# A change to a kernel

A Trainium2 kernel in raw Bass. Each change is traced through the code before it is run; then its result is given, and at the end why.

## The inputs

From the reference program:

~~~python
D_MODEL = 1024
BATCH = 1
SEQ = 256
DEPTH = 2
N_MEM = 256
EPS = 1e-6
CONV_W = 512
CONV_K = 31
POOL_W = 512
POOL_GROUPS = 4
POOL_GW = POOL_W // POOL_GROUPS
POOL_WINDOWS = (2, 4, 8, 16)
MLSTM_W = 1024
MLSTM_HEADS = 4
MLSTM_DH = MLSTM_W // MLSTM_HEADS
MLSTM_CONV_K = 4
MLSTM_CHUNK = 64
N_BRANCH = 3
IN_COLS = 2 * CONV_W + POOL_W + 4 * MLSTM_W + 2 * MLSTM_HEADS + N_BRANCH * D_MODEL
XA_HEADS = 4
XA_DH = D_MODEL // XA_HEADS
D_FF = 2816
N_EXPERTS = 8
TOP_K = 2
D_FF_EXPERT = 3584
MOE_BLOCK = 128
N_DENSE = (DEPTH + 1) // 2
N_MOE = DEPTH // 2
kernel_name = "hybrid_conv_pool_mlstm_xattn_moe"
~~~

The reference program's inputs, by name, type and shape:

~~~text
x: float32 [1, 256, 1024]
mem: float32 [1, 256, 1024]
mem_norm_g: float32 [1024]
norm_mix_g: float32 [2, 1024]
w_in: float32 [2, 1024, 8712]
b_in: float32 [2, 8712]
conv_dw_w: float32 [2, 31, 512]
conv_dw_b: float32 [2, 512]
conv_ln_g: float32 [2, 512]
conv_ln_b: float32 [2, 512]
w_conv_out: float32 [2, 512, 1024]
pool_w: float32 [2, 4, 128, 128]
pool_scale: float32 [2, 512]
w_pool_out: float32 [2, 512, 1024]
mlstm_conv_w: float32 [2, 4, 2048]
mlstm_conv_b: float32 [2, 2048]
mlstm_norm_g: float32 [2, 1024]
w_mlstm_out: float32 [2, 1024, 1024]
w_out: float32 [2, 1024, 1024]
norm_xattn_g: float32 [2, 1024]
xa_wq: float32 [2, 1024, 1024]
xa_wk: float32 [2, 1024, 1024]
xa_wv: float32 [2, 1024, 1024]
xa_wo: float32 [2, 1024, 1024]
norm_ffn_g: float32 [2, 1024]
ffn_w1: float32 [1, 1024, 2816]
ffn_w3: float32 [1, 1024, 2816]
ffn_w2: float32 [1, 2816, 1024]
router_w: float32 [1, 1024, 8]
moe_w1: float32 [1, 8, 1024, 3584]
moe_w3: float32 [1, 8, 1024, 3584]
moe_w2: float32 [1, 8, 3584, 1024]
final_norm_g: float32 [1024]
~~~

## The kernel

This version passes the check below. Parts that the changes do not touch are left out, as marked.

~~~python
from contextlib import ExitStack
import concourse.bass as bass
from concourse import mybir
F32 = mybir.dt.float32
F32R = mybir.dt.float32r
I32 = mybir.dt.int32
ALU = mybir.AluOpType
ACT = mybir.ActivationFunctionType
AX = mybir.AxisListType.X
P = 128
T = 256
TT = T // P
D = 1024
KB = D // P
# ... lines 15 to 21 left out
HEADS = 4
# ... lines 23 to 26 left out
C_A, C_B, C_POOL, C_Q, C_K, C_V, C_Z, C_I, C_F, C_G = 0, 512, 1024, 1536, 2560, 3584, 4608, 5632, 5636, 5640
CH = 2048
RAW = 3
SPL = 3
# ... lines 31 to 43 left out
N_FFG = D_FF // T
# ... lines 45 to 52 left out
NGE = D_FFE // FG
N_EXP = 6 * NGE
ERAW = 6
SLOTS = 128
N_OVER = (2 * T - 1) // (SLOTS + 1)
NBLK = NE + N_OVER
XW = NBLK + 1
def expert_chunks():
    seq = []
    for g in range(NGE):
        seq += [("w1", g, 0), ("w1", g, 1), ("w3", g, 0), ("w3", g, 1)]
        if g:
            seq += [("w2", g - 1, 0), ("w2", g - 1, 1)]
    return seq + [("w2", NGE - 1, 0), ("w2", NGE - 1, 1)]
ESEQ = expert_chunks()
SUMS_AT = 4 * ERAW
X_BANKS = (7, 2)
X_BANKS_ALONE = (7, 6)
TURN_LAST = ("w2", NGE - 2, 0)
POST_FIRST = (("w3", NGE - 1, 1), TURN_LAST)
ROWS_AT = ESEQ.index(("w1", 3, 0))
assert len(ESEQ) == N_EXP and N_EXP % ERAW == 0 and N_EXP % SPL == 0
E_AT = {key: m for m, key in enumerate(ESEQ)}
def bank_plan():
    steps = []
    for c, (kind, i) in enumerate(MIX):
        steps.append((("chunk", c), 2 if kind in ("pw", "wp", "wc") else 1))
    plan, last, n = {}, [None] * 4, 0
    for key, count in steps:
        plan[key] = []
        for part in range(count):
            plan[key].append((n % 4, last[n % 4]))
            last[n % 4] = (key, part)
            n += 1
    return plan
SCORES = (11, 15, 19, 23)
HIDDEN_STD = SCORES[-1] + 3
GATE_ROWS = AT["q", 0]
HIDDEN_T = AT["wp", 1]
HIDDEN_BANK = 4
HIDDEN_SPLIT = AT["gc", 1]
LN_MEAN, LN_VAR = AT["wm", 1], AT["wm", 3]
# ... lines 95 to 100 stand in the diff
    count = {2: 3, 3: 3, 5: 3, 7: 3, 9: 3, 11: 3, 13: 4, 15: 4, 19: 4, 20: 4, 21: 3, 22: 1, 23: 3, 24: 3, 25: 2, 26: 2, 27: 2, 28: 2, 29: 3,
             31: 3, 32: 4}
    todo = [(0, k) for k in range(6)]
    for k in range(CONV_K):
        todo += [(1, k)] + ([(0, k + 6)] if k + 6 < CONV_K else [])
    plan = {}
    for j, n in count.items():
        plan[j], todo = todo[:n], todo[n:]
    assert not todo
    return plan
TAPS = tap_plan()
HALF = T
class Signal:
    def __init__(self, ctx, nc, name, mixer, ffn=0, before=0):
        self.sem = ctx.enter_context(nc.semaphore(name))
        self.before, self.mixer, self.layer = before, mixer, mixer + ffn
    def at(self, layer, n):
        return layer * self.layer + (self.before + n)
    @property
    def moe(self):
        return self.before + self.layer + self.mixer
class Chain:
    def __init__(self, eng, sem, per_layer):
        self.eng, self.sem, self.per_layer, self.base, self.n = eng, sem, per_layer, 0, 0
    def did(self, ins):
        ins.then_inc(self.sem, 1)
        self.n += 1
        return self.n
    def need(self, n):
        self.eng.wait_ge(self.sem, self.base + n)
    def link(self, ins):
        self.need(self.did(ins))
def trunk(nc, w, out):
    ctx = ExitStack()
    with ctx:
        def sb(name, shape, dt=F32):
            return ctx.enter_context(nc.sbuf_tensor(name, shape, dt))
        def sem(name):
            return ctx.enter_context(nc.semaphore(name))
        def sig(name, mixer, ffn=0, before=0):
            return Signal(ctx, nc, name, mixer, ffn, before)
        raw = [sb(f"raw{i}", [P, CH]) for i in range(RAW)]
        w_hi = [sb(f"w_hi{i}", [P, CH], F32R) for i in range(SPL)]
        w_lo = [sb(f"w_lo{i}", [P, CH], F32R) for i in range(SPL)]
        a_hi, a_lo = sb("a_hi", [P, KB, T], F32R), sb("a_lo", [P, KB, T], F32R)
        b_pair = sb("b_pair", [P, 2, KB, T], F32R)
        b_hi, b_lo = (b_pair[:, i, :, :] for i in range(2))
        h = sb("h", [P, KB, T])
        mem_t = sb("mem_t", [P, KB, T])
        xf = sb("xf", [P, KB, T])
        q_t, k_t = sb("q_t", [P, KB, T]), sb("k_t", [P, KB, T])
        vx = sb("vx", [P, TT, HEADS, DH + 1])
        z_sig = sb("z_sig", [P, KB, T])
        u_pad = sb("u_pad", [P, CB, CONV_K - 1 + T])
        c31 = sb("c31", [P, CB, T])
        area = sb("area", [P, 2120])
        cacc = sb("cacc", [P, 4, T])
        vb_pool = sb("vb_pool", [P, D])
        sgb = sb("sgb", [P, 2, T])
        rstd = sb("rstd", [P, 2, T])
        dec = sb("dec", [P, 2, 3 * P])
        wdk = sb("wdk", [P, 2, 3 * P])
# ... lines 163 to 176 stand in the diff
        xcols = sb("xcols", [P, 4, HEADS, TT])
        eps = sb("eps", [P, 1])
        pre = area[:, 0:4 * 259].rearrange("p (c t) -> p c t", c=4)
        u_pool = area[:, 1036:1036 + NG * 271].rearrange("p (c t) -> p c t", c=NG)
        gates = area[:, 0:CH].rearrange("p (s t) -> p s t", s=8)
        pooled = vb_pool[:, :].rearrange("p (c t) -> p c t", c=NG)
        sq = cacc[:, :, :].rearrange("p (s c) t -> p s (c t)", s=2)
        def col(j, r):
            return par[:, j, r:r + 1]
        R_GATE, R_NORM, R_CB, R_LG, R_LB, R_PS, R_MB = 44, 68, 92, 96, 100, 104, 108
        R_MW, R_MG, R_MEMG = 0, 64, 72
        PAR_ROWS = (124, 124, 80)
        def flat2(t):
            return t[:, :, :].rearrange("p a b -> p (a b)")
        e_raw = [*raw, flat2(mem_t), area, flat2(xf)]
        h_tok = q_t[:, :, :].rearrange("p (t k) n -> p t (k n)", t=TT)
        y_hi_e, y_lo_e = (flat2(t)[:, 0:D] for t in (b_hi, b_lo))
        sel_t = flat2(b_hi)[:, D:D + T]
        x_rows, y_rows = flat2(h)[:, 0:D], flat2(h)[:, D:2 * D]
        slot_src = flat2(k_t)[:, 16:16 + 3 * TT].rearrange("p (t c) -> p t c", t=TT)
        gate_src, gate_col, slot_vals = slot_src[:, :, 0], flat2(k_t)[:, 8:9], flat2(k_t)[:, 40:43]
        gate_next = slot_vals[:, 0:1]
        spare_row, spare_neg, row_sum = (flat2(k_t)[:, f:f + 1] for f in (24, 32, 48))
        before = flat2(k_t)[:, D:D + P]
        iota_slot = flat2(k_t)[:, D + P:D + 2 * P]
        vflat = vx[:, :, :, :].rearrange("p a b c -> p (a b c)")
        sel = vflat[:, 0:T].rearrange("p (t s) -> p t s", t=TT)
        x_hi, x_lo = (flat2(t)[:, 0:D].rearrange("p (k s) -> p k s", k=KB) for t in (a_hi, a_lo))
        hid_e = [tuple(flat2(t)[:, D + i * FG:D + (i + 1) * FG].rearrange("p (k s) -> p k s", k=4) for t in (a_hi, a_lo)) for i in range(2)]
        act_e = [flat2(z_sig)[:, i * FG:(i + 1) * FG] for i in range(2)]
        rw = flat2(wif)[:, 0:KB * NE].rearrange("p (k e) -> p k e", k=KB)
        rt = flat2(u_pad)
        take = iter(range(0, 1144, 8))
        x_tok, mem_tok, xn_tok = (t[:, :, :].rearrange("p (t k) n -> p t (k n)", t=TT) for t in (q_t, k_t, xf))
        junk = (flat2(cacc), flat2(c31))
        g_rows, g_first = wdk[0:KB, 0, 0:P], rstd[:, 0, 0:KB]
        x_stat, m_stat = ([small[:, f + 2 * i:f + 2 * i + 2] for i in range(3)] for f in (48, 54))
        f_stat = [small[:, f:f + n] for f, n in ((52, 4), (56, 2), (58, 2), (60, 2))]
        f_junk = [vflat[:, T + i * 512:T + (i + 1) * 512] for i in range(3)] + [flat2(z_sig)[:, D:D + 512]]
        f_tile = (flat2(cacc), flat2(c31))
        r_stat = [small[:, 48 + 2 * i:50 + 2 * i] for i in range(2)]
        def table(n):
            first = next(take)
            for _ in range((n + 7) // 8 - 1):
                next(take)
            return rt[:, first:first + n]
# ... lines 223 to 235 left out
        ids = sb("ids", [1, 16], I32)
        take_row, add_row = sb("take_row", [P, 1], I32), sb("add_row", [P, 1], I32)
        h_rows = nc.dram_tensor("h_rows", (T, D), F32).ap()
        h_sums = nc.dram_tensor("h_sums", (T + SLOTS, D), F32).ap()
        ps = [ctx.enter_context(nc.psum_tensor(f"ps{i}", [P, 512], F32)) for i in range(8)]
# ... lines 241 to 250 left out
        const_done = sem("constants_done")
# ... lines 252 to 289 left out
        m_bcast = sig("max_broadcast", HEADS)
# ... lines 291 to 341 left out
        def esig(name, per_block, before=0):
# ... lines 343 to 356 left out
        def fsig(name, per_tail, before=0):
# ... lines 358 to 369 left out
        dve_chain, act_chain, pool_chain = sem("dve_chain"), sem("act_chain"), sem("pool_chain")
# ... lines 371 to 374 left out
        def chunk_source(layer, c):
# ... lines 376 to 380 left out
            first = {"cb": C_B, "ca": C_A, "q": C_Q, "k": C_K, "v": C_V, "pu": C_POOL, "z": C_Z, "ga": C_G, "gb": C_G + D, "gc": C_G + 2 * D}
            if kind in first:
                return cols("w_in", first[kind] + i * T)
# ... lines 384 to 401 left out
        def _(sp):
# ... lines 403 to 440 left out
            sp.wait_ge(const_done, CONSTS)
# ... lines 442 to 479 left out
                    sp.wait_ge(pads_done.sem, pads_done.moe)
                elif m == 5:
                    sp.wait_ge(tok_t, 8)
                src = expert_source(e, m)
                sp.dma_start(shaped(e_raw[m % ERAW], src), src).then_inc(e_landed[m % ERAW], 16)
            def expert_block(b, e):
                for m in range(SPL, N_EXP):
                    expert_load(b, m, e)
                sp.wait_ge(ids_done, 1)
                nxt = sp.value_load(ids[0:1, bass.ds(b + 1, 1)], min_val=0, max_val=NE - 1)
                for m in range(SPL):
                    expert_load(b + 1, m, nxt)
            sp.sem_inc(e_lo.sem, ERAW)
            for m in range(SPL):
                expert_load(0, m, 0)
            def store(b):
                for n in range(2):
                    c = slice(n * 512, (n + 1) * 512)
                    sp.wait_ge(f_out.sem, f_out.at(b, n + 1))
                    sp.dma_start(out[0, 0:P, c], f_tile[0][:, c]).then_inc(out_sem, 16)
                    sp.wait_ge(f_act.sem, f_act.at(b, F_STD + n + 1))
                    sp.dma_start(out[0, P:2 * P, c], f_tile[1][:, c]).then_inc(out_sem, 16)
            with sp.Fori(0, NE - 1) as b:
                expert_block(b, b)
            for m in range(SPL, N_EXP):
                expert_load(NE - 1, m, NE - 1)
                if m == SUMS_AT:
                    sp.wait_ge(added.sem, added.at(NE - 1, 0))
                    for tt in range(TT):
                        sp.dma_start(f_tile[tt], h_sums[tt * P:(tt + 1) * P, :]).then_inc(tail_in, 16)
            store(NE - 1)
            more = sp.value_load(ids[0:1, NBLK + 1:NBLK + 2], min_val=NE, max_val=NBLK)
            with sp.Fori(NE, NBLK) as b:
                with sp.If(b < more):
                    e = sp.value_load(ids[0:1, bass.ds(b, 1)], min_val=0, max_val=NE - 1)
                    for m in range(N_EXP):
                        expert_load(b, m, e)
                    store(b)
                    sp.wait_ge(out_sem, 64 * b - 64 * (NE - 2))
                    sp.sem_inc(free, 1)
            sp.wait_ge(out_sem, 64)
        @block.gpsimd
        def _(pool):
# ... lines 523 to 529 stand in the diff
            for g, win in enumerate(POOL_WINDOWS):
                for t in range(win - 1):
                    last = ch.did(pool.memset(rcnt[:, g, t:t + 1], 1.0 / (t + 1)))
# ... lines 533 to 540 stand in the diff
            pool.memset(u_pad[:, :, 0:CONV_K - 1], 0.0).then_inc(const_done, 1)
            pool.memset(vx[:, :, :, DH:DH + 1], 1.0).then_inc(const_done, 1)
            pool.memset(pre[:, :, 0:MCONV_K - 1], 0.0).then_inc(const_done, 1)
            pool.memset(u_pool[:, :, 0:15], 0.0).then_inc(pads_done.sem, 1)
            def mixer(layer):
                for hd in range(HEADS):
                    pool.wait_ge(dec_exp.sem, dec_exp.at(layer, hd + 1))
                    d = dec[:, hd % 2, :].rearrange("p (b t) -> p b t", b=3)[:, 0:3:2, :]
                    pool.affine_select(out=d, in_=d, compare_op=ALU.is_ge, fill=0.0, base=0,
                                       pattern=[[0, 2], [1, P]], channel_multiplier=-1).then_inc(dec_done.sem, 1)
                pool.wait_ge(y_done.sem, y_done.at(layer, 4))
                ch.did(pool.memset(pre[:, :, 0:MCONV_K - 1], 0.0))
                ch.need(ch.n)
                pool.memset(u_pool[:, :, 0:15], 0.0).then_inc(pads_done.sem, 1)
            for layer in range(DEPTH):
                mixer(layer)
            pool.wait_ge(xs_mul.sem, xs_mul.moe)
            ch.link(pool.memset(before, 1.0))
            pool.affine_select(out=before, in_=before, compare_op=ALU.is_gt, fill=0.0, base=0,
                               pattern=[[1, P]], channel_multiplier=-1).then_inc(e_const, 1)
            pool.iota(iota_slot, pattern=[[1, P]], base=0, channel_multiplier=0, allow_small_or_imprecise_dtypes=True).then_inc(e_const, 1)
            pool.iota(iota8, pattern=[[1, NE]], base=0, channel_multiplier=0, allow_small_or_imprecise_dtypes=True).then_inc(e_const, 1)
            pool.iota(iota8p, pattern=[[1, NE]], base=NE, channel_multiplier=0, allow_small_or_imprecise_dtypes=True).then_inc(e_const, 1)
            pool.memset(zero8, 0.0).then_inc(e_const, 1)
            pool.memset(by_block, 0.0).then_inc(e_const, 1)
            for tt in range(TT):
                pool.iota(slot_src[:, tt, 1:2], pattern=[[1, 1]], base=tt * P, channel_multiplier=1, allow_small_or_imprecise_dtypes=True).then_inc(e_const, 1)
                pool.memset(slot_src[:, tt, 2:3], 1.0).then_inc(e_const, 1)
            pool.iota(spare_row, pattern=[[1, 1]], base=T, channel_multiplier=1, allow_small_or_imprecise_dtypes=True).then_inc(e_const, 1)
            pool.iota(spare_neg, pattern=[[1, 1]], base=-T, channel_multiplier=-1, allow_small_or_imprecise_dtypes=True).then_inc(e_const, 1)
            pool.sem_inc(added.sem, 1)
            pool.wait_ge(tok_c, 8)
            pool.dma_start(h_rows.rearrange("(t p) d -> p t d", p=P), h_tok).then_inc(rows_out, 16)
            pool.wait_ge(tok_c, 10)
            pool.wait_ge(g_c, 4)
            for tt in range(TT):
                pool.dma_start(h_sums[tt * P:(tt + 1) * P, :], f_tile[tt]).then_inc(rows_out, 16)
            pool.dma_start(h_sums[T:T + SLOTS, :], f_tile[0]).then_inc(rows_out, 16)
            pool.wait_ge(rows_out, 64)
            with pool.Fori(0, NE - 1) as b:
                pool.wait_ge(rows_read.sem, rows_read.at(b + 1, 4))
                pool.sem_inc(free, 1)
# ... lines 583 to 588 left out
                pool.indirect_dma_start(out=h_sums, out_offset=bass.IndirectOffsetOnAxis(ap=add_row[:, 0:1], axis=0), in_=y_rows, in_offset=None,
                                        bounds_check=T + SLOTS - 1, compute_op=ALU.add).then_inc(y_added.sem, 16)
# ... lines 591 to 614 left out
        def as_f32(a):
            return a.bitcast(F32)
        DEN, SS, STD, RST, TMP, NMAX, XSUM, XREC = 0, 8, 16, 24, 32, 48, 50, 52
        @block.scalar
        def _(act):
# ... lines 620 to 663 left out
            def forget_rows(layer):
                act.wait_ge(if_dve.sem, if_dve.at(layer, 1))
                ch.link(act.activation(rows[:, 2, :], rows[:, 1, :], ACT.Abs))
                ch.link(act.activation(rows[:, 3, :], rows[:, 2, :], ACT.Exp, scale=-1.0))
                act.activation(rows[:, 2, :], rows[:, 3, :], ACT.Ln, bias=1.0).then_inc(if_act.sem, 1)
            def bound_row(layer):
                act.wait_ge(if_dve.sem, if_dve.at(layer, 2))
                act.activation(rows[:, 2, :], rows[:, 3, :], ACT.Exp).then_inc(if_act.sem, 1)
            def decay(layer, hd):
                act.wait_ge(m_bcast.sem, m_bcast.at(layer, hd + 1))
# ... lines 674 to 695 left out
            def x_exp(layer, hd):
# ... lines 697 to 699 left out
                for tt in range(TT):
                    ins = act.activation(z_sig[:, 2 * (hd % 2) + tt, :], ps[4 + hd % 2][:, tt * T:(tt + 1) * T], ACT.Exp,
                                         bias=xcols[:, 0, hd, tt:tt + 1], scale=DH ** -0.5, accum_out=xcols[:, 1, hd, tt:tt + 1])
                ins.then_inc(xexp.sem, 1)
            def x_copy(layer, hd):
# ... lines 705 to 708 left out
                act.activation(flat(z_sig[:, s:s + 2, :]), ps[6][:, :], ACT.Copy).then_inc(xp_c.sem, 1)
# ... lines 710 to 712 left out
            def first(layer, j):
# ... lines 714 to 728 left out
                elif kind == "z":
                    biased(layer, j, lambda n: z_sig[:, 2 * i + n, :], ACT.Sigmoid, C_Z // P + 2 * i, z_done)
# ... lines 731 to 815 left out
            def first_norm():
                act.wait_ge(const_done, 1)
# ... lines 818 to 860 left out
            def mixer(layer):
                if layer == 0:
                    first_norm()
                if layer == 0:
                    act.wait_ge(const_done, CONSTS)
# ... lines 866 to 868 left out
                if layer:
                    split(layer, SPL)
                    std(layer, 0)
                    first(layer, 0)
                    later(layer, 0)
                    norm_hi(layer, 0, a_hi)
                for c in range(SPL + layer, N_MIX + SPL):
                    first(layer, c - SPL)
# ... lines 877 to 890 left out
            def dense(layer):
                def silu(g):
# ... lines 893 to 895 left out
                    z = z_sig[:, 2 * (g % 2):2 * (g % 2) + 2, :]
                    act.activation(z, z, ACT.Silu).then_inc(ff_silu.sem, 1)
                def gated_hi(g):
                    act.wait_ge(ff_mul.sem, ff_mul.at(layer, g + 1))
                    s, d = 2 * (g % 2), 2 * (g % 4)
                    act.activation(a_hi[:, d:d + 2, :], z_sig[:, s:s + 2, :], ACT.Copy).then_inc(ff_hi.sem, 1)
# ... lines 902 to 929 left out
            def e_post(b, m, last=False):
                kind, g, i = ESEQ[m]
                if m == N_EXP - 1 and not last:
# ... lines 933 to 952 left out
                if last and (kind, g, i) == ("w3", 0, 1):
# ... lines 954 to 956 left out
                if (kind, g, i) == ("w3", 1, 1) and not last:
                    act.wait_ge(rows_read.sem, rows_read.at(b, 4))
                    act.activation(gate_col, gate_next, ACT.Copy)
                if m == E_AT["w2", NGE - 2, 1]:
                    if last:
# ... lines 962 to 964 left out
            def e_block(b, last=False):
                for t in range(SPL, N_EXP + SPL):
                    first = ESEQ[t - SPL] in POST_FIRST
                    if first:
                        e_post(b, t - SPL, last)
                    if t < N_EXP:
                        e_split(b, t)
                    if not first:
                        e_post(b, t - SPL, last)
                    if t >= N_EXP and not last:
# ... lines 975 to 1000 left out
            with act.Fori(0, NE - 1) as b:
                e_block(b)
            e_block(NE - 1, True)
            tail(NE - 1)
            act.wait_ge(ids_done, 1)
            more = act.value_load(ids[0:1, NBLK + 1:NBLK + 2], min_val=NE, max_val=NBLK)
            with act.Fori(NE, NBLK) as b:
                with act.If(b < more):
                    for m in range(SPL):
                        e_split(b, m)
                    gather_hi(b, X_BANKS_ALONE)
                    e_block(b, True)
                    tail(b)
        @block.vector
        def _(dve):
            ch = Chain(dve, dve_chain, 0)
            def lo(dst, whole, hi):
                return dve.tensor_tensor(dst, whole, as_f32(hi), ALU.subtract)
            def split(layer, c, n=CH):
                dve.wait_ge(hi_done.sem, hi_done.at(layer, c + 1))
                lo(w_lo[c % SPL][:, 0:n], raw[c % RAW][:, 0:n], w_hi[c % SPL][:, 0:n]).then_inc(lo_done.sem, 1)
            def multiplied(layer, j):
                dve.wait_ge(pe_chunk.sem, pe_chunk.at(layer, j + 1))
            def e_split(b, m):
                dve.wait_ge(e_hi.sem, e_hi.at(b, m + 1))
                lo(w_lo[m % SPL][:, :], e_raw[m % ERAW][:, 0:CH], w_hi[m % SPL][:, :]).then_inc(e_lo.sem, 1)
            def factor(layer, n):
                dve.wait_ge(std_done.sem, std_done.at(layer, n + 1))
                ch.link(dve.reciprocal(rstd[:, 1, :], rstd[:, 0, :]))
            def norm(layer, n, g_row, hi, lo_t):
                def low(j):
                    dve.wait_ge(n_hi.sem, n_hi.at(layer, 4 * n + j + 1))
                    lo(lo_t[:, 2 * j:2 * j + 2, :], xf[:, 2 * j:2 * j + 2, :], hi[:, 2 * j:2 * j + 2, :]).then_inc(n_lo.sem, 1)
                for j in range(4):
                    for k in (2 * j, 2 * j + 1):
                        ins = dve.scalar_tensor_tensor(xf[:, k, :], h[:, k, :], col(0, g_row + k), rstd[:, 1, :], ALU.mult, ALU.mult)
                    ins.then_inc(xf_done.sem, 1)
                    if j:
                        low(j - 1)
                low(3)
            def gate_scans(layer):
                dve.wait_ge(if_act.sem, if_act.at(layer, 1))
# ... lines 1043 to 1049 stand in the diff
                if j >= 2:
                    dve.wait_ge(qk_done.sem, qk_done.at(layer, j - 1))
                marks = [0, 0]
                for k in range(MCONV_K):
                    for i in range(2):
                        s, c = 2 * (j % 2) + i, 8 * (QK[j][0] == "k") + 2 * QK[j][1] + i
                        src, dst, tap = pre[:, s, k:k + T], cacc[:, s, :], col(2, R_MW + 16 * k + c)
                        if k:
                            ch.need(marks[i])
                            ins = dve.scalar_tensor_tensor(dst, src, tap, dst, ALU.mult, ALU.add)
                        else:
                            ins = dve.tensor_scalar(dst, src, tap, col(0, R_MB + c), ALU.mult, ALU.add)
                        if k == MCONV_K - 1 and i == 1:
                            ins.then_inc(qk_conv.sem, 1)
                        elif k < MCONV_K - 1:
                            marks[i] = ch.did(ins)
            def conv31(layer, j):
                for pair, k in TAPS.get(j, ()):
                    dve.wait_ge(u_done.sem, u_done.at(layer, pair + 1))
                    for c in (2 * pair, 2 * pair + 1):
                        src, dst, tap = u_pad[:, c, k:k + T], c31[:, c, :], col(1, k * CB + c)
                        if k:
                            ch.need(tap_marks[c])
                            ins = dve.scalar_tensor_tensor(dst, src, tap, dst, ALU.mult, ALU.add)
                        else:
                            ins = dve.tensor_scalar(dst, src, tap, col(0, R_CB + c), ALU.mult, ALU.add)
                        tap_marks[c] = ch.did(ins)
                        if k == CONV_K - 1 and c == CB - 1:
                            ch.need(tap_marks[c])
                            add_blocks(c31, ln_added)
            def pooling(layer):
                dve.wait_ge(pool_pre.sem, pool_pre.at(layer, 2))
                sums = pool_sums
                for g, win in enumerate(POOL_WINDOWS):
                    u = u_pool[:, g, :]
                    cur = u
                    for lev in range(g + 1):
                        sh = 1 << lev
                        nxt = sums[lev % 2]
                        ch.link(dve.tensor_tensor(nxt[:, 2 * sh - 1:271], cur[:, 2 * sh - 1:271], cur[:, sh - 1:271 - sh], ALU.add))
                        cur = nxt
                    ch.did(dve.scalar_tensor_tensor(pooled[:, g, :], cur[:, 15:271], 1.0 / win, u[:, 15:271], ALU.mult, ALU.subtract))
                    ch.link(dve.tensor_tensor(small[:, TMP:TMP + 16], cur[:, 15:31], rcnt[:, g, :], ALU.mult))
                    ins = dve.tensor_tensor(pooled[:, g, 0:16], small[:, TMP:TMP + 16], u[:, 15:31], ALU.subtract)
# ... lines 1094 to 1100 left out
            def hidden(layer, hd):
                dve.wait_ge(num_mul.sem, num_mul.at(layer, hd + 1))
                for tt in range(TT):
# ... lines 1104 to 1108 left out
                    ch.did(ins) if tt == 0 else ins.then_inc(hid_done.sem, 1)
            def merge(layer, j, n, parts):
                multiplied(layer, j)
                for i in range(parts):
# ... lines 1113 to 1117 left out
                    else:
                        ch.link(dve.tensor_tensor(g, g, bank(("chunk", j), i)[:, :], ALU.mult))
                        dve.tensor_tensor(y, y, g, ALU.add).then_inc(gate_used.sem, 1)
            def merge_conv(layer, j, i):
                for part in range(2):
# ... lines 1123 to 1129 left out
                    dve.tensor_tensor(y, y, g, ALU.add).then_inc(y_done.sem, 1)
                    if part == 0:
                        merged_lo(layer, q)
            def residual(layer, j, i, done):
                multiplied(layer, j)
                s = flat(h[:, 2 * i:2 * i + 2, :])
                dve.tensor_tensor(s, s, bank(("chunk", j))[:, :], ALU.add).then_inc(done.sem, 1)
# ... lines 1137 to 1139 left out
            def x_probs(layer, hd):
# ... lines 1141 to 1145 left out
                for tt in range(TT):
                    s = z_sig[:, 2 * (hd % 2) + tt, :]
# ... lines 1148 to 1160 left out
            def gained_lo(j):
                dve.wait_ge(n_hi.sem, n_hi.at(0, 8 + j + 1))
                for n in (2 * j, 2 * j + 1):
                    ins = dve.scalar_tensor_tensor(b_lo[:, n, :], h[:, n, :], col(0, R_NORM + 16 + n), as_f32(b_hi[:, n, :]), ALU.mult, ALU.subtract)
                ins.then_inc(n_lo.sem, 1)
            def add_squares(layer, n, j):
                dve.wait_ge(squared.sem, squared.at(layer, 4 * n + j + 1))
                s, t = flat(xf[:, 0:2, :]), flat(xf[:, 2 * j:2 * j + 2, :])
                ch.link(dve.tensor_tensor(s, s, t, ALU.add))
                if j == 3:
                    dve.tensor_tensor(xf[:, 0, :], xf[:, 0, :], xf[:, 1, :], ALU.add).then_inc(sq_add.sem, 1)
            def add_blocks(src, done):
                ch.link(dve.tensor_tensor(cacc[:, 0:2, :], src[:, 0:2, :], src[:, 2:4, :], ALU.add))
                dve.tensor_tensor(cacc[:, 0, :], cacc[:, 0, :], cacc[:, 1, :], ALU.add).then_inc(done.sem, 1)
            tap_marks = [0] * CB
            def first(layer, j):
                kind, i = MIX[j]
                if kind == "v":
# ... lines 1179 to 1181 left out
                    for tt in range(TT):
                        ins = dve.tensor_tensor(vx[:, tt, hd, 0:DH], bank(("chunk", j))[:, tt * DH:(tt + 1) * DH], vb_pool[:, hd * DH:(hd + 1) * DH], ALU.add)
# ... lines 1184 to 1188 left out
                if kind == "ca":
# ... lines 1190 to 1194 left out
                    for n in range(2):
                        src = u[:, n, :] if layer else bank(("chunk", j))[:, n * HALF:(n + 1) * HALF]
                        ins = dve.scalar_tensor_tensor(u[:, n, :], src, col(0, C_A // P + 2 * i + n), sgb[:, n, :], ALU.add, ALU.mult)
# ... lines 1198 to 1227 left out
            def later(layer, j):
# ... lines 1229 to 1231 left out
                if j == GATE_ROWS:
                    dve.wait_ge(if_mul.sem, if_mul.at(layer, 1))
                    dve.wait_ge(ifb_in.sem, ifb_in.at(layer, 32))
                    ch.did(dve.tensor_scalar(rows[:, 0, :], ps[5][0:HEADS, 0:T], if_bias[0:HEADS, :], None, ALU.add))
                    dve.tensor_scalar(rows[:, 1, :], ps[5][32:32 + HEADS, 0:T], if_bias[32:32 + HEADS, :], None, ALU.add).then_inc(if_dve.sem, 1)
# ... lines 1237 to 1258 left out
                if j == LN_MEAN:
                    dve.wait_ge(ln_sum.sem, ln_sum.at(layer, 1))
                    ch.link(dve.tensor_scalar(rstd[:, 1, :], ps[5][:, 0:T], 1.0 / CONV_W, None, ALU.mult))
                    for c in range(CB):
                        ins = dve.tensor_tensor(c31[:, c, :], c31[:, c, :], rstd[:, 1, :], ALU.subtract)
# ... lines 1264 to 1272 left out
                if j == HIDDEN_T:
                    for hd in range(HEADS):
                        dve.wait_ge(hid_t.sem, hid_t.at(layer, hd + 1))
                        for e in range(2):
                            k = 2 * hd + e
                            ins = dve.scalar_tensor_tensor(k_t[:, k, :], ps[HIDDEN_BANK + hd][:, e * HALF:(e + 1) * HALF], col(2, R_MG + k),
                                                           z_sig[:, k, :], ALU.mult, ALU.mult)
# ... lines 1280 to 1284 left out
                if j == WO0:
                    for k in range(KB):
                        dve.wait_ge(mem_hi.sem, mem_hi.at(layer, k + 1))
                        dve.scalar_tensor_tensor(b_lo[:, k, :], mem_t[:, k, :], col(2, R_MEMG + k), as_f32(b_hi[:, k, :]), ALU.mult, ALU.subtract).then_inc(mem_lo.sem, 1)
                if layer and j == XO0:
                    ch.did(dve.tensor_scalar(sel_t, h[:, 0, :], 0.0, None, ALU.mult))
                    ch.did(dve.tensor_scalar(y_hi_e, flat2(h)[:, 0:D], 0.0, None, ALU.mult))
# ... lines 1292 to 1317 left out
            def first_norm():
# ... lines 1319 to 1326 left out
                def gained(k):
                    if k % 2 == 0:
                        dve.wait_ge(n_hi.sem, k // 2 + 1)
                    ins = dve.scalar_tensor_tensor(a_lo[:, k, :], ps[k // 2][:, (k % 2) * T:(k % 2 + 1) * T], g_first[:, k:k + 1], as_f32(a_hi[:, k, :]),
                                                   ALU.mult, ALU.subtract)
# ... lines 1332 to 1346 left out
            def mixer(layer):
# ... lines 1348 to 1355 left out
                if layer:
                    split(layer, SPL)
                    factor(layer, 0)
                    first(layer, 0)
                    later(layer, 0)
                    norm(layer, 0, R_NORM, a_hi, a_lo)
                for c in range(SPL + layer, N_MIX + SPL):
                    first(layer, c - SPL)
# ... lines 1364 to 1378 left out
            def dense(layer):
                each = rstd[:, 1:2, :].broadcast_to([P, 2, T])
                def halves(dst, i):
                    for n in range(2):
                        ins = dve.tensor_reduce(dst[:, n, :], ps[2 * i + n][:, :].rearrange("p (a t) -> p t a", a=2), AX, ALU.add)
                    ins.then_inc(ff_read.sem, 1)
                def scaled(g):
# ... lines 1386 to 1388 left out
                    z = z_sig[:, 2 * (g % 2):2 * (g % 2) + 2, :]
# ... lines 1390 to 1395 left out
                def gated(g):
                    multiplied(layer, N_MIX + FF_SEQ.index(("up", g, 1)))
                    s, d = 2 * (g % 2), 2 * (g % 4)
                    z = z_sig[:, s:s + 2, :]
# ... lines 1400 to 1406 left out
                    lo(a_lo[:, d:d + 2, :], z_sig[:, s:s + 2, :], a_hi[:, d:d + 2, :]).then_inc(ff_lo.sem, 1)
# ... lines 1408 to 1419 left out
                def low(j):
                    dve.wait_ge(glu_hi.sem, glu_hi.at(1, j + 1))
                    for n in (2 * j, 2 * j + 1):
                        ins = dve.scalar_tensor_tensor(b_lo[:, n, :], h[:, n, :], col(0, R_NORM + n), as_f32(b_hi[:, n, :]), ALU.mult, ALU.subtract)
                    ins.then_inc(glu_lo.sem, 1)
                for i in range(4):
# ... lines 1426 to 1430 left out
                    dve.tensor_tensor(s, s, ps[4 + i][:, :], ALU.add).then_inc(h_ff.sem, 1)
# ... lines 1432 to 1456 left out
            def slot_rows(b, src):
# ... lines 1458 to 1460 left out
                dve.scalar_tensor_tensor(row_sum, slot_vals[:, 2:3], spare_neg, slot_vals[:, 1:2], ALU.mult, ALU.add).then_inc(rows_read.sem, 1)
                dve.wait_ge(rows_read.sem, rows_read.at(b, 2))
                dve.tensor_tensor(row_sum, row_sum, spare_row, ALU.add).then_inc(rows_read.sem, 1)
# ... lines 1464 to 1469 left out
            def e_post(b, m, last=False):
                kind, g, i = ESEQ[m]
                if m == N_EXP - 1 and not last:
# ... lines 1473 to 1475 left out
                if m == N_EXP - 1:
                    dve.wait_ge(g_copied.sem, g_copied.at(b, 1))
                    for n in range(2):
                        dve.wait_ge(ye_done.sem, ye_done.at(b, n + 1))
                        c = slice(n * 512, (n + 1) * 512)
                        dve.scalar_tensor_tensor(y_lo_e[:, c], ps[4 + n][:, :], gate_col, as_f32(y_hi_e[:, c]), ALU.mult, ALU.subtract).then_inc(y_lo_done.sem, 1)
# ... lines 1482 to 1491 left out
                if (kind, g, i) == ("w3", 1, 1) and not last:
# ... lines 1493 to 1496 left out
                if m == ROWS_AT + 1 and not last:
                    slot_rows(b + 1, ps[7][:, 0:3])
                if m == E_AT["w2", NGE - 2, 1] and not last:
                    gather_lo(b + 1, X_BANKS)
            def e_block(b, last=False):
                for t in range(SPL, N_EXP + SPL):
                    first = ESEQ[t - SPL] in POST_FIRST
                    if first:
                        e_post(b, t - SPL, last)
                    if t < N_EXP:
                        e_split(b, t)
                    if not first:
                        e_post(b, t - SPL, last)
                    if t >= N_EXP and not last:
                        e_split(b + 1, t - N_EXP)
            def route():
# ... lines 1513 to 1519 left out
                for top, pick, one in ((best, pick1, oh1), (second, pick2, oh2)):
# ... lines 1521 to 1523 left out
                    both(lambda tt, c: dve.scalar_tensor_tensor(cand[tt], cand[tt], -float(NE), iota8p, ALU.mult, ALU.add))
                    both(lambda tt, c: dve.tensor_reduce(pick[:, c], cand[tt], AX, ALU.min))
                    both(lambda tt, c: dve.tensor_scalar(one[tt], iota8, pick[:, c], None, ALU.is_equal))
                    if top is best:
                        dve.wait_ge(tok_std, 3 + TT)
                        dve.reciprocal(r_stat[1], r_stat[0]).then_inc(x_scaled, 1)
                        both(lambda tt, c: dve.scalar_tensor_tensor(logit[tt], one[tt], -3e38, raw_logit[tt], ALU.mult, ALU.add))
                for tt in range(TT):
                    ins = dve.tensor_tensor(r_mask[tt], oh1[tt], oh2[tt], ALU.add)
                ins.then_inc(mask_done, 1)
                ch.link(dve.tensor_tensor(gap, second, best, ALU.subtract))
# ... lines 1535 to 1541 left out
                ch.link(dve.tensor_scalar(g1, gap_e, 1.0, None, ALU.add))
# ... lines 1543 to 1545 left out
                both(lambda tt, c: dve.scalar_tensor_tensor(r_gate[tt], oh2[tt], g2[:, c], r_gate[tt], ALU.mult, ALU.add))
                ch.link(dve.tensor_copy(by_block[:, 5:7, 0:NE], by_expert[:, 5:7, :]))
                gates_of(0)
            def further_blocks():
                ch.link(dve.tensor_copy(total, ps[5][:, 32:32 + NE]))
                ch.link(dve.tensor_scalar(over, total, float(SLOTS), None, ALU.is_gt))
                ch.link(dve.tensor_tensor_scan(incl, zero8, over, 0.0, ALU.add, ALU.add))
                ch.link(dve.tensor_tensor(excl, incl, over, ALU.subtract))
# ... lines 1554 to 1560 left out
                for j in range(N_OVER):
                    ins = dve.tensor_reduce(by_block[:, :, NE + j:NE + j + 1], prods[j], AX, ALU.add)
                ch.link(ins)
                r = by_block[:, 1:1 + TT, NE:NE + N_OVER]
                ch.link(dve.tensor_scalar(r, r, -float(SLOTS), None, ALU.add))
                ch.link(dve.tensor_scalar(ids_f[:, NBLK + 1:NBLK + 2], incl[:, NE - 1:NE], float(NE), None, ALU.add))
# ... lines 1567 to 1577 left out
            def tail(b):
# ... lines 1579 to 1586 left out
                dve.tensor_tensor(f_stat[1], f_stat[0][:, 0:TT], f_stat[0][:, TT:2 * TT], ALU.add).then_inc(f_dve.sem, 1)
# ... lines 1588 to 1616 left out
        def _(pe):
# ... lines 1618 to 1628 left out
            def project(layer, c, xh, xl, ready=None, blocks=KB, first=0):
# ... lines 1630 to 1635 left out
                for k in range(blocks):
# ... lines 1637 to 1642 left out
                    for i in range(outs):
                        dst = bank(("chunk", c), i // 2)[:, (i % 2) * HALF:(i % 2 + 1) * HALF]
                        cols = slice(i * P, (i + 1) * P)
                        ins = three(dst, wh[:, k, cols], wl[:, k, cols], xh[:, first + k, :], xl[:, first + k, :],
# ... lines 1647 to 1675 left out
                pe.wait_ge(squared.sem, squared.at(layer, 4 * n + j + 1))
                for i in range(2):
                    ins = pe.matmul(ps[4][:, 0:T], ones[:, :], sq[:, j % 2, i * T:(i + 1) * T], start=(j == 0 and i == 0), stop=(j == 3 and i == 1),
                                    skip_group_check=True)
                ins.then_inc(summed.sem, 1)
            def sum_added(layer, n):
                pe.wait_ge(sq_add.sem, sq_add.at(layer, n))
                pe.matmul(ps[4][:, 0:T], ones[:, :], xf[:, 0, :], start=True, stop=True).then_inc(summed.sem, 1)
                pe.sem_inc(summed.sem, 3)
            def router_pair(layer, n, j):
                if j == 0:
                    pe.wait_ge(rw_scaled, KB)
                pe.wait_ge(h_att.sem, h_att.at(layer, j + 1))
                for k in (2 * j, 2 * j + 1):
                    for tt in range(TT):
                        ins = pe.matmul(ps[5][:, tt * NE:(tt + 1) * NE], h[:, k, tt * P:(tt + 1) * P], rw[:, k, :],
                                        start=(k == 0 and tt == 0), stop=(k == KB - 1), skip_group_check=True)
                if j == 3:
                    ins.then_inc(logits_mul, 1)
                pe.wait_ge(squared.sem, squared.at(layer, 4 * n + j + 1))
                for i in range(2):
                    for tt in range(TT):
                        c = i * T + tt * P
                        ins = pe.matmul(ps[4][:, tt:tt + 1], sq[:, j % 2, c:c + P], ones[:, 0:1], start=(j == 0 and i == 0 and tt == 0),
                                        stop=(j == 3 and i == 1), skip_group_check=True)
                ins.then_inc(summed.sem, 1)
            def input_forget(layer):
                pe.wait_ge(tok_c, 4)
                pe.wait_ge(wif_split.sem, wif_split.at(layer, 2))
                pe.wait_ge(par_c.sem, par_c.at(layer, 1))
                for k in range(KB):
                    ins = three(ps[5][0:36, 0:T], wif_hi[:, k, :], wif_lo[:, k, :], a_hi[:, k, :], a_lo[:, k, :], k == 0, k == KB - 1)
                ins.then_inc(if_mul.sem, 1)
            def gate_columns(layer):
                pe.wait_ge(if_dve.sem, if_dve.at(layer, 2))
                pe.wait_ge(if_act.sem, if_act.at(layer, 2))
                for n, row in enumerate((0, 2)):
                    for tt in range(TT):
                        c = 8 * n + 4 * tt
                        ins = pe.transpose(ps[6][:, c:c + HEADS], rows[:, row, tt * P:(tt + 1) * P], ident[0:HEADS, 0:HEADS])
                ins.then_inc(if_tr.sem, 1)
            def scores(layer, hd):
# ... lines 1718 to 1724 stand in the diff
                        k = 2 * hd + e
                        ins = pe.matmul(ps[5][:, c0:c0 + T - t0], k_t[:, k, st * P:(st + 1) * P], q_t[:, k, t0:T],
                                        start=(st == 0 and e == 0), stop=(e == 1), skip_group_check=True)
                ins.then_inc(score_mul.sem, 1)
            def numerators(layer, hd):
                pe.wait_ge(wdk_done.sem, wdk_done.at(layer, hd + 1))
                if hd:
                    pe.wait_ge(hid_done.sem, hid_done.at(layer, hd))
                pe.wait_ge(v_done.sem, v_done.at(layer, hd + 1))
                s = wdk[:, hd % 2, :]
                pe.matmul(ps[6][:, 0:DH + 1], s[:, 0:P], vx[:, 0, hd, :], start=True, stop=True)
                pe.matmul(ps[7][:, 0:DH + 1], s[:, P:T], vx[:, 0, hd, :], start=True, stop=False)
                pe.matmul(ps[7][:, 0:DH + 1], s[:, T:3 * P], vx[:, 1, hd, :], start=False, stop=True).then_inc(num_mul.sem, 1)
            def hidden_transpose(layer):
                for hd in range(HEADS):
                    pe.wait_ge(hid_nrm.sem, hid_nrm.at(layer, hd + 1))
                    for e in range(2):
                        for tt in range(TT):
                            ins = pe.transpose(ps[HIDDEN_BANK + hd][:, e * T + tt * P:e * T + (tt + 1) * P],
                                               q_t[:, 2 * hd + tt, e * P:(e + 1) * P], ident[:, :])
                    ins.then_inc(hid_t.sem, 1)
            def ln_sums(layer, done):
                pe.matmul(ps[5][:, 0:T], ones[:, :], cacc[:, 0, :], start=True, stop=True).then_inc(done.sem, 1)
            def x_scores(layer, hd):
                pe.wait_ge(xq_done.sem, xq_done.at(layer, hd + 1))
                pe.wait_ge(xk_done.sem, xk_done.at(layer, HEADS))
                if hd >= 2:
                    pe.wait_ge(xexp.sem, xexp.at(layer, hd - 1))
                for tt in range(TT):
                    for e in range(2):
                        k = 2 * hd + e
                        ins = pe.matmul(ps[4 + hd % 2][:, tt * T:(tt + 1) * T], q_t[:, k, tt * P:(tt + 1) * P], k_t[:, k, :],
                                        start=(tt == 0 and e == 0), stop=(e == 1), skip_group_check=True)
                ins.then_inc(xs_mul.sem, 1)
            def x_transpose(layer, hd):
                pe.wait_ge(xprob.sem, xprob.at(layer, hd + 1))
                if hd:
                    pe.wait_ge(xp_c.sem, xp_c.at(layer, hd))
                for m in range(TT):
                    for tt in range(TT):
                        ins = pe.transpose(ps[6][:, m * T + tt * P:m * T + (tt + 1) * P], z_sig[:, 2 * (hd % 2) + tt, m * P:(m + 1) * P], ident[:, :])
                ins.then_inc(xp_t.sem, 1)
            def x_output(layer, hd):
# ... lines 1768 to 1771 left out
                for e in range(2):
                    for m in range(TT):
                        ins = pe.matmul(ps[X_OUT_BANK[hd]][:, e * T:(e + 1) * T], vx[:, m, hd, e * P:(e + 1) * P], z_sig[:, 4 + 2 * (hd % 2) + m, :],
# ... lines 1775 to 1829 left out
            def turn_pairs(src, first, done):
                for i in range(4):
                    for dd in range(2):
                        for tt in range(TT):
                            c = (2 * i + dd) * P
                            ins = pe.transpose(ps[first + i][:, dd * T + tt * P:dd * T + (tt + 1) * P], src[:, tt, c:c + P], ident[:, :])
# ... lines 1836 to 1880 left out
            def dense(layer):
                for j, (what, g, i) in enumerate(FF_SEQ):
# ... lines 1883 to 1898 left out
                    else:
# ... lines 1900 to 1902 left out
                        last = g == N_FFG - 1
                        for n, k in [(n, k) for n in range(KB) for k in range(2)] if last else [(n, k) for k in range(2) for n in range(KB)]:
                                x = 2 * (g % 4) + k
                                cols = slice(n * P, (n + 1) * P)
                                ins = three(ps[4 + n // 2][:, (n % 2) * HALF:(n % 2 + 1) * HALF], wh[:, k, cols], wl[:, k, cols],
                                            a_hi[:, x, :], a_lo[:, x, :], g == 0 and k == 0 and n % 2 == 0, last and k == 1)
                                if last and k and n in (1, 3, 5):
# ... lines 1910 to 1916 left out
            pe.wait_ge(const_done, CONSTS)
# ... lines 1918 to 1950 left out
            for n, (lhs, tt, first, last) in enumerate(((before, 0, True, True), (ones[:, :], 0, True, False), (before, 1, False, True),
                                                        (ones[:, :], 0, True, False), (ones[:, :], 1, False, True))):
                c = 16 + NE * (0, 1, 1, 2, 2)[n]
                ins = pe.matmul(ps[5][:, c:c + NE], lhs, r_mask[tt], start=(n == 0), stop=last, skip_group_check=True)
# ... lines 1955 to 2009 left out
            def e_block(b, last=False, over=False):
                for m, (kind, g, i) in enumerate(ESEQ):
                    e_chunk(b, m, over)
                    if m == ROWS_AT and not last:
                        slot_rows(b + 1, ps[7][:, 0:3])
                    if last and (kind, g, i) == ("w3", 0, 1):
# ... lines 2016 to 2025 left out
                    if (kind, g, i) == ("w2", NGE - 2, 1) and not last:
                        turn_rows(b)
                    if last and (kind, g, i) == ("w2", NGE - 2, 1):
# ... lines 2029 to 2097 left out
~~~

## The check

Each version is built for the chip and then run in the instruction-level simulator with its race detector on. The run must end, and the outputs must be finite and agree with the reference within bounds. A version can fail by a data race, a semaphore race, a deadlock, NaN or inf, wrong values, a read of memory that it has not written, or a refusal by the build. The simulator fills memory that was never written with NaN and refuses most reads of bytes that still belong to an earlier tile.

## Change 1, to the kernel above

~~~diff
--- before.py
+++ after.py
@@ -95,6 +95,7 @@
 X_OUT_AFTER = {AT["xq", 3]: (0,), AT["xv", 2]: (1,), AT["xv", 3]: (2, 3)}
 PLAN = bank_plan()
 MEM_STEPS = (0, 1, 3)
+M_ROWS = 32 + HEADS
 X_OUT_BANK = (7, 7, 7, 5)
 CONSTS = 9
 def tap_plan():
@@ -163,14 +164,15 @@
         wif = sb("wif", [P, KB, 36])
         wif_hi, wif_lo = sb("wif_hi", [P, KB, 36], F32R), sb("wif_lo", [P, KB, 36], F32R)
         ident, ones = sb("ident", [P, P]), sb("ones", [P, P])
-        selh = sb("selh", [HEADS, HEADS, P])
+        selh = sb("selh", [M_ROWS, HEADS, P], F32R)
         rcnt = sb("rcnt", [P, NG, 16])
         prow = sb("prow", [P, 3, P])
         par = sb("par", [P, 3, P])
         if_bias = sb("if_bias", [36, 1])
         rows = z_sig[0:HEADS, 0:4, :]
         pool_sums = [xf[:, 2 * i:2 * i + 2, :].rearrange("p a b -> p (a b)") for i in range(2)]
-        m_row = sb("m_row", [HEADS, T])
+        m_row = rows[:, 1, :]
+        m_halves = sb("m_halves", [M_ROWS, T], F32R)
         zrow = sb("zrow", [HEADS, T])
         gcols = sb("gcols", [P, 16])
         small = sb("small", [P, 64])
@@ -523,7 +525,8 @@
             ch = Chain(pool, pool_chain, 0)
             pool.memset(eps[:, :], EPS).then_inc(const_done, 1)
             ch.did(pool.memset(ident[:, :], 0.0))
-            ch.did(pool.memset(selh[:, :, :], 0.0))
+            ch.did(pool.memset(z_sig[0:M_ROWS, 0:3, :], 0.0))
+            sel_src = z_sig[0:M_ROWS, 0:2, :].rearrange("p a (b t) -> p (a b) t", t=P)
             for g, win in enumerate(POOL_WINDOWS):
                 last = ch.did(pool.memset(rcnt[:, g, :], 1.0 / win))
             ch.need(last)
@@ -533,8 +536,13 @@
             ch.need(last)
             pool.affine_select(out=ident[:, :], in_=ident[:, :], compare_op=ALU.not_equal, fill=1.0, base=0,
                                pattern=[[-1, P]], channel_multiplier=1).then_inc(const_done, 1)
-            pool.affine_select(out=selh[:, :, :], in_=selh[:, :, :], compare_op=ALU.not_equal, fill=1.0, base=0,
-                               pattern=[[-1, HEADS], [0, P]], channel_multiplier=1).then_inc(const_done, 1)
+            for first in (0, 32):
+                at = sel_src[first:first + HEADS, :, :]
+                last = ch.did(pool.affine_select(out=at, in_=at, compare_op=ALU.not_equal, fill=1.0, base=0,
+                                                 pattern=[[-1, HEADS], [0, P]], channel_multiplier=1))
+            ch.need(last)
+            pool.tensor_copy(m_halves[:, :], z_sig[0:M_ROWS, 2, :])
+            pool.tensor_copy(selh[:, :, :], sel_src).then_inc(const_done, 1)
             pool.memset(ones[:, :], 1.0).then_inc(const_done, 1)
             pool.memset(wif[:, :, :], 0.0).then_inc(const_done, 1)
             pool.memset(zrow[:, :], 0.0).then_inc(const_done, 1)
@@ -1043,7 +1051,9 @@
                 ch.link(dve.scalar_tensor_tensor(rows[:, 1, :], rows[:, 1, :], 0.0, rows[:, 2, :], ALU.min, ALU.subtract))
                 ch.link(dve.tensor_tensor_scan(rows[:, 3, :], zrow[:, :], rows[:, 1, :], 0.0, ALU.add, ALU.add))
                 ch.link(dve.tensor_tensor(rows[:, 0, :], rows[:, 0, :], rows[:, 3, :], ALU.subtract))
-                ch.link(dve.tensor_tensor_scan(m_row[:, :], zrow[:, :], rows[:, 0, :], 0.0, ALU.add, ALU.max))
+                ch.link(dve.tensor_tensor_scan(m_row, zrow[:, :], rows[:, 0, :], 0.0, ALU.add, ALU.max))
+                ch.link(dve.tensor_copy(m_halves[0:HEADS, :], m_row[:, :]))
+                ch.link(dve.tensor_tensor(m_halves[32:M_ROWS, :], m_row[:, :], as_f32(m_halves[0:HEADS, :]), ALU.subtract))
                 dve.scalar_tensor_tensor(rows[:, 3, :], rows[:, 3, :], -1.0, m_row[:, :], ALU.mult, ALU.subtract).then_inc(if_dve.sem, 1)
             def conv4(layer, j):
                 dve.wait_ge(qk_pre.sem, qk_pre.at(layer, j + 1))
@@ -1718,7 +1728,7 @@
                 if hd:
                     pe.wait_ge(dec_exp.sem, dec_exp.at(layer, hd))
                     pe.wait_ge(wdk_done.sem, wdk_done.at(layer, hd))
-                pe.matmul(ps[4][:, 0:T], selh[:, hd, :], m_row[:, :], start=True, stop=True).then_inc(m_bcast.sem, 1)
+                pe.matmul(ps[4][:, 0:T], selh[:, hd, :], m_halves[:, :], start=True, stop=True).then_inc(m_bcast.sem, 1)
                 pe.wait_ge(qk_done.sem, qk_done.at(layer, 2 * hd + 2))
                 for st, (c0, t0) in enumerate(((0, 0), (T, P))):
                     for e in range(2):
~~~

### Trace

1. The hunks in order.
- Hunk 1 adds `M_ROWS = 32 + HEADS` = 36; `CONSTS` stays 9.
- Hunk 2 makes `selh` [36, 4, 128] F32R, makes `m_row` an alias of `rows[:, 1, :]` = `z_sig[0:4, 1, :]`, and adds `m_halves` [36, 256] F32R.
- Hunk 3 replaces the memset of `selh` by a memset of `z_sig[0:36, 0:3, :]` on `pool_chain` and defines `sel_src`.
- Hunk 4 replaces one `affine_select` by two (partitions 0:4 and 32:36 of `sel_src`), then `ch.need(last)`, a copy into `m_halves` with no increment, and a copy into `selh` that increments `const_done`.
- Hunk 5 scans into the new `m_row` and adds two vector writes, `m_halves[0:4]` and `m_halves[32:36]`.
- Hunk 6 makes the matmul into `ps[4][:, 0:T]` read `selh[:, hd, :]` and `m_halves` over 36 partitions.

2. Space. `selh` holds 4 × 128 × 4 = 2048 bytes per partition before and after. `m_row` gave up 256 × 4 = 1024 bytes and `m_halves` takes 1024. The total is unchanged.

3. Does `const_done` still reach 9? Printed increments after the change: `eps` 1, `ident` 2, the copy into `selh` 3, `ones` 4, `wif` 5, `zrow` 6, `u_pad` 7, `vx` 8, `pre` 9. One increment left, one came in. `act.wait_ge(const_done, 1)` is still answered by `eps`, and `CONSTS` matches.

4. The pool chain. With `base` 0: `ident` is 1, the `z_sig` memset 2, the four `rcnt` memsets 3 to 6, and `ch.need(last)` waits for 6, all increments issued so far. The small memsets number 1 + 3 + 7 + 15 = 26, giving 32, waited for. The two selects are 33 and 34; they read bytes of memset 2, covered by the wait for 6. `ch.need(last)` waits for 34 before both copies. Later `ch.did` and `ch.need(ch.n)` count through `self.n`, so the two extra increments carry along.

5. The selector values. `sel_src` views `z_sig[0:36, 0:2, :]`, 512 contiguous floats, as [36, 4, 128], the shape of `selh`. For `first` = 0 the expression p − head is zero on the diagonal, where `fill=1.0` lands. For `first` = 32 the result depends on whether the channel index counts from the operand's first partition. The Trainium skill does not say. With `base=0` in both trips the code relies on relative counting. Under absolute counting rows 32:36 stay zero, the low half drops out, and the broadcast differs only by a rounding residue. Neither reading gives NaN. Start partitions 0 and 32 are quadrant starts, and all operands are SBUF.

6. First reads of `m_halves`. The matmul reads partitions 0 to 35. Partitions 4 to 31 are written only by `pool.tensor_copy(m_halves[:, :], z_sig[0:M_ROWS, 2, :])`, whose source slot 2 was zeroed by the memset of `0:3`. So no unwritten byte meets the zero rows of `selh`, provided that copy has completed.

7. Is that copy's completion observed? It carries no `then_inc`. The next pool instruction, the copy into `selh`, increments `const_done`, and `pe.wait_ge(const_done, CONSTS)` and the scalar engine's wait for `CONSTS` see all nine. The Trainium skill, in GPSIMD Engine Reference, states that an instruction completes when all eight cores have finished reading and their writes have landed, and that each core starts the next instruction when it finishes its share of the one before. Its warning concerns a pool instruction reading partitions another core wrote in the previous one. The two copies do not read each other's output. Both span partitions 0 to 35, cores 0 to 2, so each core passes the `m_halves` share before its `selh` share. That puts the unsignalled copy ahead of increments 3 to 9. This is the thinnest ordering in the change.

8. Later writers of the same bytes. The vector engine first writes `rows[:, 0, :]` after `if_mul`, which the tensor engine increments after its wait for `CONSTS`; the pool's reads of `z_sig` are thus behind it. `m_halves[0:4]` is written after `if_act` reaches `at(layer, 1)`, from the scalar engine, which waited for `CONSTS` in layer 0. The `z` chunks write `z_sig` from the scalar engine after the same wait. Any use of `z_sig` inside the `first_norm` bodies is left out.

9. Does the alias of `m_row` destroy live data? Slot 1 is read by `forget_rows` (Abs), finished through `ch.link` before `if_act` 1. It is rewritten by the min/subtract and read by the first scan, which is linked. The max scan then reads `zrow` and slot 0 and writes slot 1, with no overlap. `bound_row` reads slot 3 and writes slot 2; `gate_columns` transposes rows `(0, 2)`. The last reader of `m_row` is the instruction that raises `if_dve` to `at(layer, 2)`, earlier than the reads of slots 0, 2, 3 that the `z` overwrite already had to follow. `scores` no longer reads `m_row`. Other readers in left-out lines cannot be listed.

10. The new vector instructions. The copy reads slot 1 after the linked scan; the subtract reads `m_halves[0:4]` after the linked copy. Both SBUF inputs of the subtract start at partition 0, so the rule of the Trainium skill's VectorE: DVE Perf Modes on inputs in different quadrants is met. The output starts at partition 32; the printed `tensor_scalar(rows[:, 1, :], ps[5][32:32 + HEADS, 0:T], ...)` moves between quadrants in the opposite direction, and the page's check compares inputs only. F32R output with an `as_f32` input has the form of `lo`. The vector chain is built with `Chain(dve, dve_chain, 0)` and counts through `self.n`; the layers are Python calls, so two more links per layer shift every mark alike.

11. Tensor engine reads. Both halves are linked before the instruction that raises `if_dve` to `at(layer, 2)`, and `gate_columns` waits for that value. The old `m_row` needed the same path to `scores`. Layer 1's rewrite of `m_halves` follows `if_mul.at(1, 1)`, raised by a matmul issued after layer 0's four broadcasts, and matmuls complete in program order according to the Trainium skill's TensorE: Matmul & The Clock Gate.

12. The matmul. `selh[:, hd, :]` is [36, 128], `m_halves` [36, 256], both F32R from partition 0; the output is [128, 256] fp32, 1024 bytes in one bank, `start=True`. For hd = 0 the result is row 0 plus row 32, for hd = 3 row 3 plus row 35: high plus low equals `m_row`. The scan starts at 0.0 and takes maxima of finite values, so the subtract stays finite. Waits on `ps[4]` are untouched.

13. Weighing. Counts, shapes, space and values close. No fault is certain on any schedule. The riskiest new access is the unsignalled pool copy into `m_halves`, closed by the following `pool.tensor_copy(selh[:, :, :], sel_src).then_inc(const_done, 1)` together with the waits for `CONSTS`; a detector that gives no credit for that order would report a data race. A smaller risk is a build refusal of the F32R pool copies. The forecast is a pass.

Verdict before the run: it passes the check (chance of passing: 66 in 100).

### Result

The version failed with a data race.

~~~text
RaceCondition: Serialization hazard (Pool instruction with Q7 core 2 reading SBUF partitions 32-47 then Pool instruction with Q7 core 0 reading SBUF partitions 32-47): the earlier instruction is Pool instruction #39 and engine Pool is only synchronized with Pool instructions through #37 when the current instruction issues; two Q7 cores both reading, or both writing, the same 16 SBUF partitions at the same time can corrupt data and hang the Pool engine (seen on trn2 hardware). Make the Pool engine wait for the earlier instruction's completion before it issues the current one.
Earlier instruction:
I-1615 :  PL TensorScalarAffineSelect out=[dt.float32@ident_set:[[128, 128], [1, 128]]] in=[R[Pool_val_1065353216_1616], dt.float32@ident_set:[[128, 128], [1, 128]]] base=0 pattern=[[-1, 128]] channel_multiplier=1 compare_op=AluOpType.not_equal fill_value=nan  update:S[constants_done]++1
Current instruction:
I-1621 :  PL TensorScalarAffineSelect out=[dt.float32@z_sig_set+65536:[[2048, 4], [1, 512]]] in=[R[Pool_val_1065353216_1622], dt.float32@z_sig_set+65536:[[2048, 4], [1, 512]]] base=0 pattern=[[-1, 4], [0, 128]] channel_multiplier=1 compare_op=AluOpType.not_equal fill_value=nan  update:S[pool_chain]++1
~~~

## Trying a fix

The message pairs two Pool reads. Earlier, #39 is the `affine_select` on `ident`, 128 partitions, so Q7 core 2 serves partitions 32-47. Current is the `sel_src` select with `first` = 32: `z_sig_set+65536` with four partitions. Cores are counted from an operand's start partition, so core 0 serves partitions 32-47 there. Pool is synchronized only through #37: `ch.need(last)` waits for the memsets, while the `ident` select increments `const_done`, which Pool does not wait for. The change's `for first in (0, 32)` adds the shifted start. A repair must make Pool wait for the `ident` select before that trip. `const_done` is 2 after `eps` and `ident`, so a wait for 2 before the loop supplies it and leaves every count unchanged. The later copies start at partition 0 behind `ch.need(last)`, so they need no second wait.

~~~diff
--- before.py
+++ after.py
@@ -537,4 +537,5 @@
             pool.affine_select(out=ident[:, :], in_=ident[:, :], compare_op=ALU.not_equal, fill=1.0, base=0,
                                pattern=[[-1, P]], channel_multiplier=1).then_inc(const_done, 1)
+            pool.wait_ge(const_done, 2)
             for first in (0, 32):
                 at = sel_src[first:first + HEADS, :, :]
~~~

The wait for 2 needs both the `eps` memset and the `ident` select, issued earlier on Pool, so it cannot deadlock. Increments 3 to 9 are ordered after the wait, so they do not race with it. No count or space total moves. The two selects both use core 0. What remains are faults the first one hid: the unsignalled copy into `m_halves`, the channel index at start partition 32, and left-out uses of `z_sig`. A pass is likelier. Chance of passing: 83 in 100.

The patched version passed the check.

The run confirms that waiting for `ident` removes the reported hazard, and that the unsignalled `m_halves` copy passes as it stands; the patched version was not run on a chip. The patch cures the fault and keeps the whole change. It gives up the overlap of the `ident` select with the trip at partition 0, which needed no wait. A pass does not settle the channel index at partition 32, since by step 5 a lost low half leaves only a rounding residue.

## Why change 1 failed

The rule comes from the message: two Q7 cores must not both read, or both write, the same 16 partitions at once, even in different tensors. In a Pool compute instruction the cores count from the operand's start partition. Before the change the select that followed `ident` was on `selh`, which starts at partition 0, so each core kept to its own partitions and their order needed no wait. The message reports corruption and hangs on trn2.

The trace in hindsight. No step paired the `ident` select with the selects issued after it. Step 4 checked only their data: "they read bytes of memset 2, covered by the wait for 6". Its counts (6, 32, 33, 34) are right, but they follow `pool_chain`, and the `ident` select is not on it.

Step 5 closed on "Start partitions 0 and 32 are quadrant starts", assuming that a Pool operand at partition 32 raises only a question of values and legality. It is the only printed start of a Pool compute operand off partition 0.

Step 13's "No fault is certain on any schedule" overlooked this missing wait. Its suspect, the unsignalled `m_halves` copy that step 7 called "the thinnest ordering in the change", is unchanged in the patched version, which passed. The feared refusal of the F32R pool copies did not come either.

To carry over. When a change adds or moves a GpSimd compute instruction, list the earlier ones whose completion the Pool queue has not waited for, and count the Q7 cores of each from its operand's start partition. A wait is needed where a different core reads the same 16 partitions in both instructions, or writes them in both, in any tensor. An increment on a semaphore that only other engines wait on orders nothing on Pool itself, unless Pool then waits for something that one of them signals after that wait.
